# A change to a kernel

A Trainium2 kernel in raw Bass. Each change is traced through the code before it is run; then its result is given, and at the end why.

## The inputs

From the reference program:

~~~python
D_MODEL = 1024
BATCH = 1
SEQ = 1024
DEPTH = 1
DEC_BATCH = 1
DEC_SEQ = 32
PAST_LEN = 1024
CHUNK = 64
HA = 8
DKA = 128
DVA = 128
CONV_W = 4
QK_A = HA * DKA
VA = HA * DVA
C_CONV = 2 * QK_A + VA
HB = 8
DHB = 64
WB = HB * DHB
BAND_CHUNKS = 8
BAND_PAST = BAND_CHUNKS * CHUNK
REL_MIN = -(CHUNK - 1)
REL_MAX = 128
N_REL = REL_MAX - REL_MIN + 1
O_Z = C_CONV
O_B = O_Z + VA
O_A = O_B + HA
O_QKV_B = O_A + HA
O_GATE = O_QKV_B + 3 * WB
N_IN = O_GATE + 2 * D_MODEL
N_GROUPS = 4
EXP_PER_GROUP = 4
N_EXPERTS = N_GROUPS * EXP_PER_GROUP
D_EXPERT = 256
TOP_K = 2
ALPHA = (2 * DEPTH) ** 0.25
BETA_INIT = (8 * DEPTH) ** -0.25
LN_EPS = 1e-5
RMS_EPS = 1e-6
kernel_name = 'hybrid_streaming_encoder_step'
~~~

The reference program's inputs, by name, type and shape:

~~~text
x_prompt: float32 [1, 1024, 1024]
x_sample: float32 [1, 32, 1024]
c_prompt: float32 [1, 1024]
c_sample: float32 [1, 1024]
state_conv_a: float32 [1, 1, 3, 3072]
state_gdn: float32 [1, 1, 8, 128, 128]
cache_k_b: float32 [1, 1, 512, 8, 64]
cache_v_b: float32 [1, 1, 512, 8, 64]
ln_in_g: float32 [1024]
ln_in_b: float32 [1024]
w_mod: float32 [1, 1024, 6144]
b_mod: float32 [1, 6144]
w_in: float32 [1, 1024, 7696]
conv_w: float32 [1, 4, 3072]
a_log: float32 [1, 8]
dt_bias: float32 [1, 8]
gdn_norm_w: float32 [1, 128]
rel_bias: float32 [1, 8, 192]
w_up_a: float32 [1, 1024, 1024]
w_up_b: float32 [1, 512, 1024]
w_out: float32 [1, 1024, 1024]
ln1_g: float32 [1, 1024]
ln1_b: float32 [1, 1024]
w_rg: float32 [1, 1024, 4]
b_rg: float32 [1, 4]
w_re: float32 [1, 1024, 16]
b_re: float32 [1, 16]
w_gate_e: float32 [1, 16, 1024, 256]
w_up_e: float32 [1, 16, 1024, 256]
w_down_e: float32 [1, 16, 256, 1024]
ln2_g: float32 [1, 1024]
ln2_b: float32 [1, 1024]
~~~

## The kernel

This version passes the check below. Parts that the changes do not touch are left out, as marked.

~~~python
from contextlib import ExitStack
import numpy as np
import concourse.bass as bass
from concourse import mybir
F32 = mybir.dt.float32
F32R = mybir.dt.float32r
ALU = mybir.AluOpType
ACT = mybir.ActivationFunctionType
AX = mybir.AxisListType
P = 128
D = 1024
KD = D // P
PR = 1024
SR = 32
ROWS = PR + SR
TILES = PR // P + 1
# ... lines 17 to 29 left out
PAIRS = HB // 2
# ... lines 31 to 37 left out
MAXCH = 32
TCH = MAXCH + 4
RING = 4
TAB_E, TAB_S, TAB_END, TAB_N = 0, TCH, 2 * TCH, 2 * TCH + NE
# ... lines 42 to 46 left out
C_ID, C_CUM, C_ONE, C_NEG, C_M16, C_MOFF, C_CH0, C_CH1, C_BLK, C_VAL, C_SUM, C_IOTA = range(12)
# ... lines 48 to 50 left out
def rows_of(t):
    return P if t < TILES - 1 else SR
class Chain:
    def __init__(self, eng, sem, base=0):
        self.eng, self.sem, self.base, self.n = eng, sem, base, 0
# ... lines 56 to 58 left out
    def wait(self, n=None):
        self.eng.wait_ge(self.sem, self.base + (self.n if n is None else n))
    def link(self, ins):
        self.mark(ins)
        self.wait()
def flat2(ap):
    return ap.rearrange("p a b -> p (a b)")
class Core:
    def __init__(self, nc, ctx, dram):
        self.nc, self.ctx, self.d = nc, ctx, dram
# ... lines 69 to 73 left out
    def sem(self, name):
        s = self.nc.alloc_semaphore(name=name)
        self.used.append(s)
        return s
# ... lines 78 to 85 left out
def sb(nc, ctx, name, shape, dtype=F32):
    return ctx.enter_context(nc.sbuf_tensor(name, shape, dtype))
# ... lines 88 to 100 left out
def phase_entry(nc, c):
    d = c.d
    HALF = 512
# ... lines 104 to 108 left out
    TAB, FIRST, W = d["table"].shape[1], P - CH, KT * P
    INV = float(DHB) ** 0.5
    NSMALL = 16 * (2 + GROUPS)
    with ExitStack() as ctx:
# ... lines 113 to 128 left out
        mv = sb(nc, ctx, "mv", [P, TILES, 2])
        std = sb(nc, ctx, "std", [P, TILES])
        rstd = sb(nc, ctx, "rstd", [P, TILES])
        eps, warm = sb(nc, ctx, "eps", [P, 1]), sb(nc, ctx, "warm1", [P, 1])
# ... lines 133 to 138 left out
        x_in = [c.sem(f"n_xin{i}") for i in range(TILES)]
        x0_out, centred = c.sem("n_x0out"), c.sem("n_centred")
        l0_in = [c.sem(f"n_l0{i}") for i in range(2)]
        c_in, id_in, small, lanes_zero, silu_done, nega_done, m_step, m_taken, b_ready, b_taken = (
            c.sem("n_" + n) for n in ("cin", "idin", "small", "lanes", "silu", "nega", "mstep", "mtaken", "bready", "btaken"))
        colsT, cols, stat_done, std_done, xn, turned, xT_in, hx_done, hT_done, wba_split = (
            c.sem("n_" + n) for n in ("colsT", "cols", "stat", "std", "xn", "turned", "xTin", "hx", "hT", "wba"))
        ch_in, rest_in, sx_done, hi_done, s_split = (c.sem("n_" + n) for n in ("chin", "restin", "sx", "hi", "ssplit"))
        tab_in, tab_made, tab_out = (c.sem("n_" + n) for n in ("tabin", "tabmade", "tabout"))
        dchain, eps_set, ba_T, g_raw, g_high, g_split = (
            c.sem("n_" + n) for n in ("chain", "eps", "baT", "graw", "ghigh", "gsplit"))
        with nc.Block() as block:
            @block.sync
            def _(sp):
# ... lines 153 to 156 left out
                def x_tile(t):
                    sp.dma_start(x[t][0:rows_of(t), :], d["x"][t * P:t * P + rows_of(t), :]).then_inc(x_in[t], 16)
# ... lines 159 to 162 left out
                sp.dma_start(c.consts[:, C_ID:C_ID + 1, :], d["consts"][:, C_ID:C_ID + 1, :]).then_inc(id_in, 16)
# ... lines 164 to 171 left out
                sp.dma_start(c.consts[:, C_CH1:C_CH1 + 1, :], d["consts"][:, C_CH1:C_CH1 + 1, :]).then_inc(ch_in, 16)
# ... lines 173 to 178 left out
                bias = d["b_mod"].rearrange("(n c) -> n c", c=HALF)
                for j in range(GROUPS):
                    sp.dma_start(mod[j * LANE:(j + 1) * LANE, :], bias[j].partition_broadcast(LANE)).then_inc(small, 16)
# ... lines 182 to 187 left out
                for lo, hi in ((C_ID + 1, C_CH1), (C_CH1 + 1, NCONST)):
                    sp.dma_start(c.consts[:, lo:hi, :], d["consts"][:, lo:hi, :]).then_inc(rest_in, 16)
# ... lines 190 to 192 left out
                for t in range(TILES):
# ... lines 194 to 196 left out
                    sp.wait_ge(xn, t + 1)
                    sp.dma_start(d["x0"][t * P:t * P + rows_of(t), :], x[t][0:rows_of(t), :]).then_inc(x0_out, 16)
                sp.wait_ge(tab_out, 16)
                for h in range(HB):
                    row = d["table"][h, 0:W]
                    sp.dma_start(d["toeplitz"][h], bass.AP(row.tensor, row.offset, [[1, P], [1, W]])).then_inc(c.toep, 16)
# ... lines 203 to 205 left out
            def _(act):
# ... lines 207 to 209 left out
                act.wait_ge(eps_set, 1)
                def keep(t):
                    act.wait_ge(turned, t + 1)
                    act.activation(xT[:, :, t * P:t * P + rows_of(t)], ps[t % 2][:, :, 0:rows_of(t)], ACT.Copy).then_inc(xT_in, 1)
                act.activation(warm[:, :], eps[:, :], ACT.Sqrt)
                def spread(t):
                    act.wait_ge(stat_done, t + 1)
                    act.activation(std[0:rows_of(t), t:t + 1], mv[0:rows_of(t), t, 1:2], ACT.Sqrt,
                                   bias=eps[0:rows_of(t), :]).then_inc(std_done, 1)
# ... lines 219 to 221 left out
                def shifted(k, lo, hi, s):
                    return act.activation(xT[:, k, lo:hi], xT[:, k, lo:hi], ACT.Identity,
                                          bias=modc[:, 0, k, s:s + 1], scale=modc[:, 1, k, s:s + 1])
# ... lines 225 to 237 left out
                for k in range(KD):
                    if k == KD // 2:
                        keep(TILES - 1)
                        act.wait_ge(xT_in, TILES)
                        for q in range(KD):
                            last = shifted(q, PR, ROWS, 1)
                        last.then_inc(sx_done, 1)
# ... lines 245 to 258 left out
            def _(pe):
                def turn(t):
                    rows = rows_of(t)
                    pe.wait_ge(xn, t + 1)
# ... lines 263 to 306 left out
            def _(dve):
# ... lines 308 to 311 left out
                dve.memset(eps[:, :], LN_EPS).then_inc(eps_set, 1)
                def norm(t):
                    r, xt = rows_of(t), x[t]
                    dve.wait_ge(x_in[t], 16)
# ... lines 316 to 319 left out
                    dve.bn_aggr(mv[0:r, t, :], stats[0:r, :]).then_inc(stat_done, 1)
# ... lines 321 to 330 left out
                    dve.scalar_tensor_tensor(out=xt[0:r, :], in0=xt[0:r, :], scalar=rstd[0:r, t:t + 1], in1=l0[0:r, 1, :],
                                             op0=ALU.mult, op1=ALU.add).then_inc(xn, 1)
# ... lines 333 to 349 left out
                for k in range(KD):
# ... lines 351 to 356 left out
                    if k in BY_SCALAR:
                        dve.wait_ge(hi_done, BY_SCALAR.index(k) + 1)
# ... lines 359 to 373 left out
def phase_deltanet(nc, c):
# ... lines 375 to 380 left out
    HALF = 16
    BS = 2 * HALF
    RPB = P // BS
    QB, KB, VB, ZB = range(4)
# ... lines 385 to 412 left out
        return sum(sum(slot_steps(h, n)) for n in range(SLOTS))
# ... lines 414 to 429 left out
    with ExitStack() as ctx:
# ... lines 431 to 468 left out
        s = {n: c.sem("g_" + n) for n in (
# ... lines 470 to 474 left out
        full = [c.sem(f"g_full{g}") for g in range(NGRP)]
        free = [c.sem(f"g_free{g}") for g in range(NGRP)]
# ... lines 477 to 498 left out
        def weights_split(eng, w):
            if w in by_vector:
                eng.wait_ge(s["w_split_v"], by_vector.index(w) + 1)
            else:
                eng.wait_ge(s["w_split"], by_pool.index(w) + 1)
        with nc.Block() as block:
            @block.sync
            def _(sp):
# ... lines 507 to 527 left out
                for h in range(-1, HA):
# ... lines 529 to 546 left out
                    sp.dma_start(d["ya"][h], yat[:, 0:ROWS]).then_inc(s["y_out"], 16)
                sp.dma_start(d["tail"], c.tail[:, :, :, :]).then_inc(s["tail_out"], 16)
                sp.wait_ge(s["S_out"], 32 * HA)
                sp.wait_ge(s["y_out"], 16 * HA)
                sp.wait_ge(s["tail_out"], 16)
            @block.scalar
            def _(act):
# ... lines 554 to 584 left out
                def tap(a, b):
                    act.wait_ge(s["pj_taken"], 2 + NJ * (jobs.index((a, b)) + 1))
                    if a > 0:
                        last = "T_V" if b == VB else "QK"
                        act.wait_ge(full[NGRP - 1], use[a - 1, last, NGRP - 1] + 1)
                        if b == QB:
                            act.wait_ge(s["eq"], a)
                    act.activation(f[b][:, 0:CONVW], raw[b][:, 0:CONVW], ACT.Copy,
                                   scale=cw[:, a, b, 0:1]).then_inc(s["tap"], 1)
# ... lines 594 to 597 left out
                def square(a):
                    act.wait_ge(s["actv"], 3 * a + 2)
                    act.activation(sqq[:, :], f[QB][:, :], ACT.Square).then_inc(s["sq"], 1)
                def prep(a):
# ... lines 602 to 621 left out
                    act.activation(col[:, 1, :], col[:, 0, :], ACT.Sqrt).then_inc(s["rk"], 1)
# ... lines 623 to 664 left out
                act.activation(y[:, 2, :, :], y[:, 2, :, :], ACT.Exp, scale=-1.0).then_inc(s["y_act"], 1)
                act.wait_ge(s["y_act"], 2)
                act.activation(y[:, 2, :, :], y[:, 2, :, :], ACT.Ln, bias=c.one[:, :]).then_inc(s["y_act"], 1)
# ... lines 668 to 680 left out
                for h in range(-1, HA):
# ... lines 682 to 697 left out
                    for i, stage in enumerate(A2):
# ... lines 699 to 718 left out
                        if h >= 0 and stage == "B2":
                            act.wait_ge(s["ms"], h + 1)
                            act.activation(ssq[:, 2, :], ssq[:, 1, :], ACT.Sqrt).then_inc(s["rms"], 1)
# ... lines 722 to 726 left out
            def _(pool):
# ... lines 728 to 733 left out
                def blocks(a):
                    pool.wait_ge(s["x_raw"], a + 1)
                    pool.memset(X[:, HALF:BS, 0:HALF], 0.0).then_inc(s["x_off"], 1)
                    pool.wait_ge(s["x_in"], 2 * (a + 1))
# ... lines 738 to 753 left out
            def _(pe):
# ... lines 755 to 802 left out
                def norms(a):
                    pe.wait_ge(s["sq"], a + 1)
# ... lines 805 to 919 left out
            def _(dve):
                st = Chain(dve, s["chain"])
                def tap(a, b, k):
                    if k == 1:
                        dve.wait_ge(s["tap"], 3 * a + (KB, QB, VB).index(b) + 1)
# ... lines 925 to 959 left out
                def prep(a):
# ... lines 961 to 1002 left out
                    for b in range(2):
                        m = X[:, b * HALF:(b + 1) * HALF, b * HALF:(b + 1) * HALF]
                        dve.tensor_tensor(m, m, c1c[:, b * HALF:(b + 1) * HALF].unsqueeze(2).to_broadcast([P, HALF, HALF]),
                                          ALU.mult).then_inc(s["x_in"], 1)
# ... lines 1007 to 1010 left out
                    dve.wait_ge(s["x_in"], 2 * (a + 1))
# ... lines 1012 to 1033 left out
                def second(h, a, name):
# ... lines 1035 to 1074 left out
                    if name == "BT":
                        dve.wait_ge(s["o_taken"], NCHUNK * (h + 1) + 2)
                        if h > 0:
                            dve.wait_ge(s["y_out"], 16 * h)
                        st.link(dve.tensor_tensor(by_tile(yat), obuf[:, :, :], obuf[:, :, :], ALU.mult))
                    if name == "B2":
# ... lines 1081 to 1083 left out
                        dve.reciprocal(ssq[:, 1, :], ssq[:, 1, :]).then_inc(s["ms"], 1)
# ... lines 1085 to 1088 left out
                    if name == "T_O":
                        dve.wait_ge(s["pj_taken"], 2 + NJ * (jobs.index((h, ZB)) + 1))
# ... lines 1091 to 1131 left out
                for i, sem in enumerate((s["pj_taken"], s["o_taken"])):
                    dve.memset(ssq[:, 0, i:i + 1], 0.0).then_inc(sem, 2)
# ... lines 1134 to 1167 left out
def phase_attention(nc, c):
    d = c.d
    W = KT * P
# ... lines 1171 to 1174 left out
    with ExitStack() as ctx:
# ... lines 1176 to 1184 left out
        bias, brev = buf("bias", [P, 2, W]), buf("brev", [P, 2, W])
# ... lines 1186 to 1189 left out
        waits, warm = buf("waits", [P, 1]), buf("exp_warm", [P, 1])
# ... lines 1191 to 1195 left out
        psy = ctx.enter_context(nc.psum_tensor("psy", [P, 512], F32))
        pj = ctx.enter_context(nc.psum_tensor("pja", [P, 512], F32))
        s = {n: c.sem("a_" + n) for n in (
# ... lines 1199 to 1208 left out
        wm_in = [c.sem(f"a_wm{i}") for i in range(RM)]
# ... lines 1210 to 1225 left out
        with nc.Block() as block:
            @block.sync
            def _(sp):
# ... lines 1229 to 1235 left out
                def tables(p):
                    if p > 0:
                        sp.wait_ge(s["bias"], 2 * p)
                    for e in range(2):
                        sp.dma_start(brev[:, e, :], d["toeplitz"][2 * p + e]).then_inc(s["bias_in"], 16)
                def cache(p):
                    if p > 0:
                        sp.wait_ge(s["y_ready"], tile(p - 1, TILES - 1))
# ... lines 1244 to 1277 left out
                for p in range(PAIRS):
                    if p == PAIRS - 1:
# ... lines 1280 to 1283 left out
                        sp.wait_ge(s["y_ready"], tile(p - 1, TILES - 1))
# ... lines 1285 to 1311 left out
            def _(act):
# ... lines 1313 to 1331 left out
                def take_v(p, j):
                    act.wait_ge(s["vt_ready"], NJ * p + j + 1)
                    if p >= 2:
                        act.wait_ge(s["y_ready"], tile(p - 2, TILES - 1))
# ... lines 1336 to 1343 left out
                def soft(p, t, e):
# ... lines 1345 to 1348 left out
                    act.activation(pr[tile(p, t) % 2][e][:, 0:nk], x[e][:, 0:nk], ACT.Exp, scale=SCALE, bias=num[:, e, 1:2],
                                   accum_out=num[:, e, 2:3]).then_inc(s["p_ready"], 1)
                def turned(p, t, e):
                    n = keys(t)[1]
                    act.wait_ge(s["pt_ready"], unit(p, t, e))
                    if t > 0 or p > 0:
                        act.wait_ge(s["y_ready"], tile(p, t) - 1)
# ... lines 1356 to 1392 left out
            def _(pe):
# ... lines 1394 to 1449 left out
                def values(p, t, vjobs):
# ... lines 1451 to 1467 left out
                    mm.then_inc(s["y_ready"], 1)
# ... lines 1469 to 1498 left out
                for p in range(PAIRS):
# ... lines 1500 to 1503 left out
                    for i in range(TILES + 2):
# ... lines 1505 to 1510 left out
                        last = p == PAIRS - 1
# ... lines 1512 to 1529 left out
            def _(dve):
# ... lines 1531 to 1534 left out
                def soft(st, p, t, e):
# ... lines 1536 to 1539 left out
                    dve.memset(waits[:, :], 0.0)
# ... lines 1541 to 1543 left out
                def norm(st, p, t, e):
# ... lines 1545 to 1549 left out
                def out(p, t):
                    r = rows_of(t)
                    dve.wait_ge(s["y_ready"], tile(p, t))
# ... lines 1553 to 1570 left out
                for p in range(PAIRS):
                    st = Chain(dve, s["chain"], PER * p)
                    dve.wait_ge(s["bias_in"], 32 * p + 32)
                    for e in range(2):
                        dve.tensor_copy(bias[:, e, :], brev[:, e, ::-1]).then_inc(s["bias"], 1)
                    dve.wait_ge(s["bias"], 2 * p + 2)
# ... lines 1577 to 1603 left out
def phase_merge(nc, c):
# ... lines 1605 to 1612 left out
    with ExitStack() as ctx:
# ... lines 1614 to 1621 left out
        w_in = [[c.sem(f"x_w{i}{h}") for h in range(2)] for i in range(2)]
        y_in = [c.sem(f"x_y{i}") for i in range(RAW_Y)]
        w_high, w_split, y_high, y_split, g_ready, g_taken, u_ready, u_taken, mixed = (c.sem("x_" + n) for n in (
# ... lines 1625 to 1749 left out
def phase_residual(nc, c):
# ... lines 1751 to 1756 left out
    with ExitStack() as ctx:
# ... lines 1758 to 1772 left out
        stats, mv = buf("stats1", [P, 12]), buf("mv1", [P, TILES, 2])
        std, rstd = buf("std1", [P, TILES]), buf("rstd1", [P, TILES])
        eps = buf("eps1", [P, 1])
        psy = [ctx.enter_context(nc.psum_tensor(f"py{i}", [P, 1024], F32)) for i in range(2)]
# ... lines 1777 to 1779 left out
        wo_high, wo_low, mix_high, mix_low = (c.sem("r_" + n) for n in ("wohigh", "wolow", "mixhigh", "mixlow"))
        x_in, x_out, h_out = ([c.sem(f"r_{n}{i}") for i in range(2)] for n in ("xin", "xout", "hout"))
        gt_in = [c.sem(f"r_gt{g}") for g in range(3)]
        gts_in, s_done, ys_in, g_ready, g_taken = (c.sem("r_" + n) for n in ("gts", "sdone", "ysin", "gready", "gtaken"))
        l1_in, r_in, y_ready, var_ready, std_ready, x1_ready, h2_ready, xT, ha, chain, rt, res, init, h_part, x_part = (
            c.sem("r_" + n) for n in ("l1", "rin", "y", "var", "std", "x1", "h2", "xT", "ha", "chain", "rt",
# ... lines 1786 to 1790 left out
        with nc.Block() as block:
            @block.sync
            def _(sp):
                def x_tile(i):
                    sp.dma_start(x0[i % 2][0:rows_at(i), :], d["x0"][place(i), :]).then_inc(x_in[i % 2], 16)
# ... lines 1796 to 1822 left out
            def _(pe):
# ... lines 1824 to 1859 left out
                for i in range(1, TILES):
# ... lines 1861 to 1866 left out
                    if i == 1:
# ... lines 1868 to 1871 left out
                        mm.then_inc(y_ready, 2)
                    else:
                        for h in range(2):
                            for k in range(KD):
                                mm = product(k, h)
                            mm.then_inc(y_ready, 1)
# ... lines 1878 to 1890 left out
            def _(act):
                def mix_up(i):
                    if i >= 3:
                        act.wait_ge(y_ready, 2 * (i - 2))
# ... lines 1895 to 1917 left out
                for i in range(TILES):
# ... lines 1919 to 1923 left out
                    act.wait_ge(var_ready, i + 1)
                    act.activation(std[0:r, i:i + 1], mv[0:r, i, 1:2], ACT.Sqrt, bias=eps[0:r, :]).then_inc(std_ready, 1)
# ... lines 1926 to 1934 left out
            def _(dve):
                st = Chain(dve, chain)
                def mix_down(i):
                    dve.wait_ge(mix_high, i)
                    if i >= 3:
                        dve.wait_ge(y_ready, 2 * (i - 2))
# ... lines 1941 to 1947 left out
                dve.memset(eps[:, :], LN_EPS).then_inc(init, 1)
# ... lines 1949 to 1955 left out
                for i in range(TILES):
                    r, s = rows_at(i), 0 if i > 0 else 1
                    xn, src = x1[i % 2], psy[i % 2] if i > 0 else ys
# ... lines 1959 to 1965 left out
                    for h in range(2):
                        cols = slice(h * 512, (h + 1) * 512)
                        if i > 0:
                            dve.wait_ge(y_ready, 2 * (i - 1) + h + 1)
                        st.link(dve.tensor_tensor(xn[0:r, cols], src[0:r, cols], gt[0:r, 0, s, cols], ALU.mult))
                        dve.wait_ge(x_in[i % 2], 16 * (i // 2 + 1))
# ... lines 1972 to 1980 left out
                    dve.bn_aggr(mv[0:r, i, :], stats[0:r, :]).then_inc(var_ready, 1)
# ... lines 1982 to 1990 left out
                    dve.wait_ge(std_ready, i + 1)
# ... lines 1992 to 2006 left out
                    dve.wait_ge(var_ready, i + 1)
# ... lines 2008 to 2028 left out
def dispatch(nc, c, psc, pso):
# ... lines 2030 to 2040 left out
    sel, before = (buf(n, [P, TILES + 1, NE]) for n in ("sel", "before"))
# ... lines 2042 to 2057 left out
    chain, e_in, e_out, sel_ready, sum_ready, cnt_ready, small, spots, rows_T, cell, picked = (
        c.sem("d_" + n) for n in ("chain", "ein", "eout", "sel", "sum", "cnt", "small", "spots", "rowsT", "cell", "picked"))
# ... lines 2060 to 2064 left out
    def first_gathers(pool):
        pool.wait_ge(cell, 1)
        for b in range(2):
# ... lines 2068 to 2070 left out
            pool.tensor_tensor(c.waits[:, 0:1], c.waits[:, 1:2], c.waits[:, 1:2], ALU.add).then_inc(c.pool_done, 1)
            pool.indirect_dma_start(c.xg[b][:, :], None, d["h2"],
                                    bass.IndirectOffsetOnAxis(ap=c.idx[b][:, 0:1], axis=0)).then_inc(c.g_in[b], 16)
    def counts_and_rows(pe, busy):
# ... lines 2075 to 2079 left out
        pe.matmul(psc[:, 0:n], c.consts[:, C_ONE, :], flat2(before[:, :, :]), start=False, stop=True).then_inc(cnt_ready, 1)
# ... lines 2081 to 2094 left out
    def route(dve, tabled, routed):
        st = Chain(dve, chain)
# ... lines 2097 to 2100 left out
        dve.memset(c.waits[:, :], 0.0).then_inc(cell, 1)
# ... lines 2102 to 2124 left out
        st.link(dve.scalar_tensor_tensor(out=flat2(z[4][:, :, :]), in0=flat2(z[5][:, :, :]), scalar=-1e30,
                                         in1=flat2(z[3][:, :, :]), op0=ALU.mult, op1=ALU.add))
# ... lines 2127 to 2172 left out
        for j in range(2):
            dve.tensor_tensor(spot[:, j, :, :], place[:, j, :].unsqueeze(2).to_broadcast([P, TILES, P]),
                              c.consts[:, C_IOTA, :].unsqueeze(1).to_broadcast([P, TILES, P]), ALU.is_equal).then_inc(spots, 1)
        iota = c.consts[0:1, C_IOTA, 0:TCH]
# ... lines 2177 to 2196 left out
        st.link(dve.scalar_tensor_tensor(out=c.dest[:, :], in0=c.dest[:, :], scalar=spare[:, 0:1], in1=pso[:, 0:TCH],
                                         op0=ALU.mult, op1=ALU.add))
# ... lines 2199 to 2203 left out
def phase_experts(nc, c):
# ... lines 2205 to 2207 left out
    with ExitStack() as ctx:
        def pair(name, shape):
            return [sb(nc, ctx, f"{name}{i}", shape) for i in range(2)]
        xg, idx, waits = c.xg, c.idx, c.waits
        xgT, ab = pair("xgT", [P, KD - KS, P]), pair("ab", [P, DE])
        xs = [[sb(nc, ctx, f"xs{i}_{n}", [P, KS, P], F32R) for n in ("high", "low")] for i in range(2)]
        ws = [[sb(nc, ctx, f"ws{i}_{n}", [P, KS, 2 * DE], F32R) for n in ("high", "low")] for i in range(2)]
        aT, ob = pair("aTx", [P, DE // P, P]), pair("ob", [P, D])
        row0 = ctx.enter_context(nc.sbuf_tensor("row0", [P, 1], mybir.dt.int32))
# ... lines 2217 to 2232 stand in the diff
        psD = ctx.enter_context(nc.psum_tensor("psD", [P, 1024], F32))
        first_loads, first_gathers, counts_and_rows, exponents, route = dispatch(nc, c, psD[:, 0:512], psD[:, 512:1024])
        tabled, routed = c.sem("e_tabled"), c.sem("e_routed")
        pswarm = ctx.enter_context(nc.psum_tensor("ps_warm", [P, 512], F32))
        def busy(pe, count):
            for _ in range(count):
                pe.matmul(pswarm[:, :], c.consts[:, C_ID, :], flat2(c.consts[:, 0:4, :]), start=True, stop=True)
        g_in, idx_ready, pdone, o_out = c.g_in, c.idx_ready, c.pool_done, [c.sem(f"e_o{i}") for i in range(2)]
        (w_high, w_low, xT, xTa, xTd, up, sgd, a, aTt, aTs, dn, od, experts_ready, init, gt_in, gt_made, picked, mixed, dest_ready) = (
            c.sem("e_" + n) for n in ("whigh", "wlow", "xT", "xTa", "xTd", "up", "sg", "a", "aT", "aTs", "dn", "od",
# ... lines 2243 to 2245 left out
        def raw(place, i):
            return c.wgu[:, bass.ds(place, 1), PIECE * i:PIECE * (i + 1), :].rearrange("p a k c -> p (a k c)")
# ... lines 2248 to 2274 left out
        with nc.Block() as block:
            @block.sync
            def _(sp):
# ... lines 2278 to 2294 left out
                with sp.Fori(1, NE // RING) as m:
                    for e in range(RING):
                        last = sp.value_load(c.table[0:1, bass.ds(RING * m + (e - RING + TAB_END), 1)], min_val=0, max_val=MAXCH)
                        sp.wait_ge(dn, last + 2)
                        i = bass.ds(RING * m + e, 1)
                        sp.dma_start(c.wgu[:, e, :, :], d["w_gu"][i].rearrange("a p k c -> p (a k) c")).then_inc(c.w_in[e], 16)
                        sp.dma_start(c.wdn[:, e, :, :], d["w_dn"][i].rearrange("a p k c -> p (a k) c")).then_inc(c.w_in[e], 16)
                        if e == 0:
                            arrived(RING - 1, 32 * m)
                        else:
                            arrived(e - 1, 32 * m + 32)
# ... lines 2306 to 2318 stand in the diff
                first_gathers(pool)
                pool.wait_ge(init, 1)
                def gather(n, b, k):
                    if not isinstance(k, int) or k > 0:
                        pool.wait_ge(pdone, k)
                    pool.wait_ge(idx_ready, n + 1)
                    pool.tensor_tensor(waits[:, 0:1], waits[:, 1:2], waits[:, 1:2], ALU.add).then_inc(pdone, 1)
                    pool.indirect_dma_start(xg[b][:, :], None, d["h2"],
                                            bass.IndirectOffsetOnAxis(ap=idx[b][:, 0:1], axis=0)).then_inc(g_in[b], 16)
                def scatter(n, b, k, seen):
# ... lines 2329 to 2332 left out
                    pool.tensor_tensor(waits[:, 0:1], waits[:, 1:2], waits[:, 1:2], ALU.add).then_inc(pdone, 1)
                    pool.indirect_dma_start(d["x1"], bass.IndirectOffsetOnAxis(ap=sidx[b][:, 0:1], axis=0), ob[b][:, :], None,
                                            compute_op=ALU.add).then_inc(o_out[b], 16)
                for b in range(2):
                    pool.indirect_dma_start(ob[b][:, :], None, d["h2"],
                                            bass.IndirectOffsetOnAxis(ap=row0[:, 0:1], axis=0)).then_inc(o_out[b], 16)
# ... lines 2339 to 2343 left out
                    gather(2 * n + 4, 0, 4 * n + 5)
                    scatter(2 * n + 1, 1, 4 * n + 6, 16 * n + 32)
                m = turns(pool)
                scatter(2 * m, 0, 4 * m + 3, 16 * m + 16)
                scatter(2 * m + 1, 1, 4 * m + 4, 16 * m + 32)
# ... lines 2349 to 2354 stand in the diff
                busy(pe, 6)
                pe.wait_ge(tabled, 1)
                def turn(n, b, k):
                    pe.wait_ge(g_in[b], 16 * k + 16)
                    pe.wait_ge(xTa, n + 1)
                    pe.wait_ge(xTd, n + 1)
                    for i in range(KD):
                        tr = pe.transpose(psT[:, i, :], xg[b][:, i * P:(i + 1) * P], c.consts[:, C_ID, :])
                    tr.then_inc(xT, 1)
                def first(n, b):
                    e = pe.value_load(c.table[0:1, bass.ds(n + TAB_E, 1)], min_val=0, max_val=NE - 1)
                    place = pe.value_load(c.table[0:1, bass.ds(n + TAB_S, 1)], min_val=0, max_val=RING - 1)
# ... lines 2367 to 2374 left out
                    for i in range(KS, KD):
                        mm = pe.matmul(psU[b][:, :], xgT[b][:, i - KS, :], c.wgu[:, bass.ds(place, 1), i, :].rearrange("p a c -> p (a c)"),
                                       start=False, stop=(i == KD - 1))
                    mm.then_inc(up, 1)
                def turn2(n, b):
                    pe.wait_ge(a, n + 3)
                    pe.wait_ge(aTs, n + 1)
                    for i in range(DE // P):
                        tr = pe.transpose(psA[:, i * P:(i + 1) * P], ab[b][:, i * P:(i + 1) * P], c.consts[:, C_ID, :])
                    tr.then_inc(aTt, 1)
                def second(n, b, k):
                    place = pe.value_load(c.table[0:1, bass.ds(n + TAB_S, 1)], min_val=0, max_val=RING - 1)
                    pe.wait_ge(aTs, n + 2)
                    pe.wait_ge(od, n + 1)
                    for h in range(2):
                        for i in range(DE // P):
                            mm = pe.matmul(psD[:, h * 512:(h + 1) * 512], aT[b][:, i, :],
                                           c.wdn[:, bass.ds(place, 1), i, h * 512:(h + 1) * 512].rearrange("p a c -> p (a c)"),
# ... lines 2393 to 2396 left out
            def _(act):
# ... lines 2398 to 2404 left out
                def split(n, b):
                    e = act.value_load(c.table[0:1, bass.ds(n + TAB_E, 1)], min_val=0, max_val=NE - 1)
                    place = act.value_load(c.table[0:1, bass.ds(n + TAB_S, 1)], min_val=0, max_val=RING - 1)
# ... lines 2408 to 2414 left out
                    act.activation(ab[b][:, :], psU[b][:, 0:DE], ACT.Silu).then_inc(sgd, 1)
                def turn2(n, b):
                    act.wait_ge(aTt, n + 3)
                    act.wait_ge(dn, n + 1)
                    act.activation(flat2(aT[b][:, :, :]), psA[:, 0:DE], ACT.Copy).then_inc(aTs, 1)
# ... lines 2420 to 2441 stand in the diff
                    dve.nop().then_inc(tabled, 1)
                    for sem, n in ((xT, 2), (xTa, 1), (xTd, 1), (up, 2), (a, 2), (aTt, 2), (aTs, 1), (dn, 2)):
                        dve.nop().then_inc(sem, n)
                def rows_ready():
                    dve.nop().then_inc(routed, 1)
                    dve.nop().then_inc(od, 1)
                def index(n, b):
                    dve.wait_ge(xT, n + 1)
# ... lines 2450 to 2455 stand in the diff
                    dve.tensor_scalar(flat2(gt[:, :, :]), flat2(gt[:, :, :]), 1.0 / ALPHA, None, ALU.mult).then_inc(gt_made, 1)
                    dve.wait_ge(gt_made, 1)
                    dve.tensor_tensor(gt[:, 1, :], gt[:, 1, :], gt[:, 0, :], ALU.subtract).then_inc(gt_made, 1)
                    dve.wait_ge(gt_made, 2)
                def turn(n, b, k):
# ... lines 2461 to 2463 left out
                    index(n + 2, b)
                def split(n, b):
                    place = dve.value_load(c.table[0:1, bass.ds(n + TAB_S, 1)], min_val=0, max_val=RING - 1)
# ... lines 2467 to 2475 left out
                def second(n, b, k):
                    dve.wait_ge(od, n + 1)
                    dve.tensor_copy(wcol[:, 0:1], c.weights[:, bass.ds(n, 1)]).then_inc(picked, 1)
                    dve.tensor_copy(wcol[:, 1:2], c.second[:, bass.ds(n, 1)]).then_inc(picked, 1)
# ... lines 2480 to 2484 left out
                    dve.wait_ge(o_out[b], 16 * k + 16)
                    dve.tensor_copy(sidx[b][:, :], c.dest[:, bass.ds(n, 1)]).then_inc(dest_ready, 1)
                    dve.scalar_tensor_tensor(out=ob[b][:, :], in0=psD[:, :], scalar=wcol[:, 0:1], in1=mix[:, :],
                                             op0=ALU.mult, op1=ALU.mult).then_inc(od, 1)
                walk(dve, split, turn, first, nothing, second, gates)
# ... lines 2490 to 2498 stand in the diff
                        for i in range(2):
                            st.mark(dve.bn_stats(stats[0:r, i * 6:i * 6 + 6], xn[0:r, i * 512:(i + 1) * 512]))
                        st.wait()
                        dve.bn_aggr(mv[0:r, t, :], stats[0:r, :]).then_inc(var_ready, 1)
# ... lines 2503 to 2517 stand in the diff
    k = np.zeros((P, NCONST, P), np.float32)
    k[:, C_ID] = r == col
    k[:, C_CUM] = same & (r <= col)
    k[:, C_ONE] = 1.0
    k[:, C_NEG] = np.where(same & (r <= col), 0.0, -1.0e30)
    k[:, C_M16, 0:P // 2] = r % (P // 2) == col[:, 0:P // 2]
    k[:, C_M16, P // 2:P // 2 + 32] = r % 32 == col[:, 0:32]
    k[:, C_MOFF] = same & ~blk & (col < r)
    k[:, C_CH0] = 1.0
    k[:, C_CH1] = (r >= CH) & (col >= 0)
# ... lines 2528 to 2533 stand in the diff
def layout(i):
    a = {k: np.asarray(v) for k, v in i.items()}
    w_in = a["w_in"][0]
    kpc = lambda m, *shape: m.reshape((KD, P) + shape)
    o = {}
    o["x"] = np.concatenate([a["x_prompt"][0], a["x_sample"][0]], 0)
    o["cT"] = np.stack([a["c_prompt"][0].reshape(KD, P), a["c_sample"][0].reshape(KD, P)], 2).transpose(1, 0, 2)
    o["consts"] = constants()
    o["w_mod"] = kpc(a["w_mod"][0], 12, 512).transpose(2, 1, 0, 3)
    o["b_mod"] = a["b_mod"][0]
    o["a_dt"] = np.stack([a["a_log"][0], a["dt_bias"][0]])
# ... lines 2545 to 2558 left out
    o["w_out"] = kpc(a["w_out"][0], D).transpose(1, 0, 2)
    for n in ("ln1_g", "ln1_b", "ln2_g", "ln2_b"):
        o[n] = a[n][0]
    o["w_r"] = kpc(np.concatenate([a["w_rg"][0], a["w_re"][0]], 1), NG + NE).transpose(1, 0, 2)
    o["b_r"] = np.concatenate([a["b_rg"][0], a["b_re"][0]])
    gu = np.concatenate([a["w_gate_e"][0], a["w_up_e"][0]], 2)
    o["w_gu"] = gu.reshape(NE, KD, P, 2 * DE).transpose(0, 2, 1, 3)
    o["row_id"] = (np.arange(PAD, dtype=np.float32) + 1.0).reshape(TILES, P).T
    o["w_dn"] = a["w_down_e"][0].reshape(NE, DE // P, P, D).transpose(0, 2, 1, 3)
    return {k: np.ascontiguousarray(v) for k, v in o.items()}
SCRATCH = {"gate_rows": (8 * KD, P), "x0": (ROWS, D), "ya": (HA, P, ROWS), "yb": (PAIRS, P, ROWS),
           "table": (HB, 768), "g_rows": (2, HA, PAD), "toeplitz": (HB, P, KT * P), "x1": (ROWS + P, D), "h2": (ROWS, D)}
OUTPUTS = {"gdn_p": (HA, P, P), "gdn_s": (HA, P, P), "tail": (P, HA, 3, 6), "kb_p": (PAIRS, P, BAND),
           "kb_s": (PAIRS, P, SR), "vb_p": (PAIRS, P, BAND // P, P), "vb_s": (PAIRS, SR, P), "y": (ROWS, D)}
def build(nc, d):
    with ExitStack() as ctx:
        c = Core(nc, ctx, d)
        c.consts = sb(nc, ctx, "consts", [P, NCONST, P])
# ... lines 2577 to 2579 left out
        c.slots = ctx.enter_context(nc.sbuf_tensor("slots", [P, 2, TILES], mybir.dt.int32))
        c.rows, c.weights, c.second, c.dest = (sb(nc, ctx, n, [P, TCH]) for n in (
            "slot_row_cols", "slot_weights", "slot_second", "slot_dest"))
        c.table = ctx.enter_context(nc.sbuf_tensor("table", [1, NTAB], mybir.dt.int32))
        c.toep = ctx.enter_context(nc.semaphore("toep"))
        with ExitStack() as mixers, ExitStack() as inputs:
# ... lines 2586 to 2589 left out
            with ExitStack() as part, ExitStack() as mid:
# ... lines 2591 to 2593 left out
                with ExitStack() as first:
                    c.ba = sb(nc, first, "ba", [P, TILES, 2 * HA])
                    c.run(phase_entry)
                    c.raw = [mid.enter_context(nc.sbuf_tensor(f"raw{i}", [P, PAD if i == 0 else RAW], F32, side="right"))
# ... lines 2598 to 2602 left out
            mixers.enter_context(nc.sbuf_tensor("wo_room", [P, 2 * PAIRS, ROWS], F32, side="right"))
            c.wo_at = nc.sbuf_top
            c.wo = nc.alloc_sbuf_tensor_at("wo_raw", [P, KD, D], F32, offset=c.wo_at)
            c.wo_in = ctx.enter_context(nc.semaphore("wo_in"))
# ... lines 2607 to 2609 left out
        c.lng2, c.lnb2 = (sb(nc, ctx, n, [P, D]) for n in ("l2g", "l2b"))
        c.ln_in = ctx.enter_context(nc.semaphore("l2_in"))
        with ExitStack() as part:
# ... lines 2613 to 2615 left out
            c.w_in = [ctx.enter_context(nc.semaphore(f"w_in{i}")) for i in range(RING)]
            c.xg = [sb(nc, part, f"xg{i}", [P, D]) for i in range(2)]
            c.idx = [part.enter_context(nc.sbuf_tensor(f"idx{i}", [P, 1], mybir.dt.int32)) for i in range(2)]
            c.waits = sb(nc, part, "wait_cell", [P, 3])
            c.g_in = [ctx.enter_context(nc.semaphore(f"g_in{i}")) for i in range(2)]
            c.idx_ready, c.pool_done = (ctx.enter_context(nc.semaphore(n)) for n in ("idx_ready", "pool_done"))
# ... lines 2622 to 2643 left out
~~~

## The check

Each version is built for the chip and then run in the instruction-level simulator with its race detector on. The run must end, and the outputs must be finite and agree with the reference within bounds. A version can fail by a data race, a semaphore race, a deadlock, NaN or inf, wrong values, a read of memory that it has not written, or a refusal by the build. The simulator fills memory that was never written with NaN and refuses most reads of bytes that still belong to an earlier tile.

## Change 1, to the kernel above

~~~diff
--- before.py
+++ after.py
@@ -2217,16 +2217,17 @@
         gt, mix = sb(nc, ctx, "gt2", [P, 2, D]), sb(nc, ctx, "gate_mix", [P, D])
         wcol = sb(nc, ctx, "slot_factors", [P, 2])
         sidx = [ctx.enter_context(nc.sbuf_tensor(f"sidx{i}", [P, 1], mybir.dt.int32)) for i in range(2)]
-        BY_VECTOR = (0, 4)
-        by_scalar = [t for t in range(TILES) if t not in BY_VECTOR]
+        yidx = ctx.enter_context(nc.sbuf_tensor("yidx", [P, TILES], mybir.dt.int32))
+        PAIRED = (TILES - 1) // 2
         room = c.wgu[:, :, :, :].rearrange("p r k c -> p (r k c)")
         xf, junk = [room[:, t * D:(t + 1) * D] for t in range(TILES)], [room[:, t * D:(t + 1) * D] for t in (TILES, TILES + 1)]
         stats, mv = sb(nc, ctx, "stats2", [P, 12]), sb(nc, ctx, "mv2", [P, TILES, 2])
         tot, std, rstd, neg = (sb(nc, ctx, n, [P, TILES]) for n in ("tot2", "std2", "rstd2", "neg_mean"))
         eps, warm = sb(nc, ctx, "eps2", [P, 1]), sb(nc, ctx, "warm", [P, 1])
         x_in = [c.sem(f"f_xin{i}") for i in range(TILES)]
-        all_out, summed, neg_made, squared, var_ready, std_ready, norm, y_ready, y_out, chain, eps_set = (c.sem("f_" + n) for n in (
-            "allout", "sum", "neg", "sq", "var", "std", "norm", "y", "yout", "chain", "eps"))
+        all_out, summed, neg_made, squared, var_ready, std_v, std_a, norm, rstd_ready, scaled, y_ready, y_out, bias_out, y_added, y_done, chain, eps_set, yidx_set = (
+            c.sem("f_" + n) for n in ("allout", "sum", "neg", "sq", "var", "stdv", "stda", "norm", "rstd", "scaled", "y", "yout", "bias",
+                                      "yadd", "ydone", "chain", "eps", "yidx"))
         psT = ctx.enter_context(nc.psum_tensor("psT", [P, KD, P], F32))
         psU = [ctx.enter_context(nc.psum_tensor(f"psU{i}", [P, 512], F32)) for i in range(2)]
         psA = ctx.enter_context(nc.psum_tensor("psA", [P, 512], F32))
@@ -2306,13 +2307,17 @@
                 arrived(RING - 1, 32 * (NE // RING))
                 for dst, src in ((c.lng2, d["ln2_g"]), (c.lnb2, d["ln2_b"])):
                     sp.dma_start(dst[:, :], src.partition_broadcast(P)).then_inc(c.ln_in, 16)
+                sp.wait_ge(c.ln_in, 32)
+                for t in range(TILES - 1):
+                    sp.dma_start(d["y"][t * P:(t + 1) * P, :], c.lnb2[:, :]).then_inc(bias_out, 16)
                 sp.wait_ge(all_out, 1)
                 for t in range(TILES):
                     sp.dma_start(xf[t][0:rows_of(t), :], d["x1"][t * P:t * P + rows_of(t), :]).then_inc(x_in[t], 16)
-                for t in range(TILES):
-                    sp.wait_ge(y_ready, t + 1)
-                    sp.dma_start(d["y"][t * P:t * P + rows_of(t), :], xf[t][0:rows_of(t), :]).then_inc(y_out, 16)
-                sp.wait_ge(y_out, 16 * TILES)
+                sp.wait_ge(y_ready, 1)
+                last = TILES - 1
+                sp.dma_start(d["y"][last * P:last * P + rows_of(last), :], xf[last][0:rows_of(last), :]).then_inc(y_out, 16)
+                sp.wait_ge(y_out, 16)
+                sp.wait_ge(y_added, 16 * (TILES - 1))
             @block.gpsimd
             def _(pool):
                 c.retire(pool)
@@ -2349,6 +2354,16 @@
                 pool.wait_ge(o_out[1], 16 * m + 32)
                 pool.wait_ge(g_in[0], 16 * m + 32)
                 pool.tensor_tensor(waits[:, 2:3], waits[:, 1:2], waits[:, 1:2], ALU.add).then_inc(all_out, 1)
+                pool.wait_ge(all_out, 1)
+                pool.wait_ge(yidx_set, 1)
+                pool.wait_ge(bias_out, 16 * (TILES - 1))
+                for t in range(TILES - 1):
+                    if t > 0:
+                        pool.wait_ge(y_done, t)
+                    pool.wait_ge(scaled, t + 1)
+                    pool.tensor_tensor(waits[:, 2:3], waits[:, 1:2], waits[:, 1:2], ALU.add).then_inc(y_done, 1)
+                    pool.indirect_dma_start(d["y"], bass.IndirectOffsetOnAxis(ap=yidx[:, t:t + 1], axis=0), xf[t][:, :], None,
+                                            compute_op=ALU.add).then_inc(y_added, 16)
             @block.tensor
             def _(pe):
                 counts_and_rows(pe, busy)
@@ -2420,22 +2435,34 @@
                 walk(act, split, turn, first, turn2, nothing)
                 act.wait_ge(eps_set, 1)
                 act.activation(warm[:, :], eps[:, :], ACT.Sqrt)
-                for t in range(TILES):
+                def summing(t, n):
+                    act.wait_ge(x_in[t], 16)
+                    act.activation(junk[0][:, :], xf[t][:, :], ACT.Copy, accum_out=tot[:, t:t + 1]).then_inc(summed, 1)
+                def variance(t, n):
+                    act.wait_ge(summed, n + 1)
+                    act.activation(neg[:, t:t + 1], tot[:, t:t + 1], ACT.Copy, scale=-1.0 / D).then_inc(neg_made, 1)
+                    act.wait_ge(neg_made, n + 1)
+                    act.activation(junk[1][:, :], xf[t][:, :], ACT.Square, bias=neg[:, t:t + 1],
+                                   accum_out=mv[:, t, 1:2]).then_inc(squared, 1)
+                    act.wait_ge(squared, n + 1)
+                    act.activation(std[:, t:t + 1], mv[:, t, 1:2], ACT.Sqrt, bias=eps[:, 0:1], scale=1.0 / D).then_inc(std_a, 1)
+                def root(t, n):
                     r = rows_of(t)
-                    if t in BY_VECTOR:
-                        act.wait_ge(var_ready, BY_VECTOR.index(t) + 1)
-                        act.activation(std[0:r, t:t + 1], mv[0:r, t, 1:2], ACT.Sqrt, bias=eps[0:r, 0:1]).then_inc(std_ready, 1)
-                        continue
-                    n = by_scalar.index(t)
-                    act.wait_ge(x_in[t], 16)
-                    act.activation(junk[0][0:r, :], xf[t][0:r, :], ACT.Copy, accum_out=tot[0:r, t:t + 1]).then_inc(summed, 1)
-                    act.wait_ge(summed, n + 1)
-                    act.activation(neg[0:r, t:t + 1], tot[0:r, t:t + 1], ACT.Copy, scale=-1.0 / D).then_inc(neg_made, 1)
-                    act.wait_ge(neg_made, n + 1)
-                    act.activation(junk[1][0:r, :], xf[t][0:r, :], ACT.Square, bias=neg[0:r, t:t + 1],
-                                   accum_out=mv[0:r, t, 1:2]).then_inc(squared, 1)
-                    act.wait_ge(squared, n + 1)
-                    act.activation(std[0:r, t:t + 1], mv[0:r, t, 1:2], ACT.Sqrt, bias=eps[0:r, 0:1], scale=1.0 / D).then_inc(std_ready, 1)
+                    act.wait_ge(var_ready, n + 1)
+                    act.activation(std[0:r, t:t + 1], mv[0:r, t, 1:2], ACT.Sqrt, bias=eps[0:r, 0:1]).then_inc(std_v, 1)
+                def scaling(t):
+                    act.wait_ge(rstd_ready, t + 1)
+                    act.wait_ge(norm, t + 1)
+                    act.activation(xf[t][:, :], xf[t][:, :], ACT.Copy, scale=rstd[:, t:t + 1]).then_inc(scaled, 1)
+                for n in range(PAIRED):
+                    summing(2 * n + 1, n)
+                    if n > 0:
+                        scaling(2 * n - 1)
+                    root(2 * n, n)
+                    variance(2 * n + 1, n)
+                    scaling(2 * n)
+                scaling(2 * PAIRED - 1)
+                root(2 * PAIRED, PAIRED)
             @block.vector
             def _(dve):
                 def table_ready():
@@ -2450,6 +2477,7 @@
                     dve.tensor_copy(idx[b][:, :], c.rows[:, bass.ds(n, 1)]).then_inc(idx_ready, 1)
                 dve.memset(row0[:, :], 0).then_inc(init, 1)
                 dve.memset(eps[:, :], LN_EPS / ALPHA ** 2).then_inc(eps_set, 1)
+                dve.tensor_copy(yidx[:, :], c.consts[:, C_VAL, 32:32 + TILES]).then_inc(yidx_set, 1)
                 route(dve, table_ready, rows_ready)
                 def gates():
                     dve.wait_ge(gt_in, 32)
@@ -2490,9 +2518,8 @@
                 st = Chain(dve, chain)
                 dve.wait_ge(c.ln_in, 32)
                 for t in range(TILES):
-                    r, xn = rows_of(t), xf[t]
-                    if t in BY_VECTOR:
-                        n = BY_VECTOR.index(t)
+                    r, xn, n = rows_of(t), xf[t], t // 2
+                    if t % 2 == 0:
                         dve.wait_ge(x_in[t], 16)
                         if n > 0:
                             dve.wait_ge(var_ready, n)
@@ -2503,15 +2530,18 @@
                         dve.wait_ge(var_ready, n + 1)
                         dve.scalar_tensor_tensor(out=xn[0:r, :], in0=xn[0:r, :], scalar=mv[0:r, t, 0:1], in1=c.lng2[0:r, :],
                                                  op0=ALU.subtract, op1=ALU.mult).then_inc(norm, 1)
+                        dve.wait_ge(std_v, n + 1)
                     else:
-                        dve.wait_ge(squared, by_scalar.index(t) + 1)
+                        dve.wait_ge(squared, n + 1)
                         dve.scalar_tensor_tensor(out=xn[0:r, :], in0=xn[0:r, :], scalar=neg[0:r, t:t + 1], in1=c.lng2[0:r, :],
                                                  op0=ALU.add, op1=ALU.mult).then_inc(norm, 1)
-                    dve.wait_ge(std_ready, t + 1)
-                    st.link(dve.reciprocal(rstd[0:r, t:t + 1], std[0:r, t:t + 1]))
-                    dve.wait_ge(norm, t + 1)
-                    dve.scalar_tensor_tensor(out=xn[0:r, :], in0=xn[0:r, :], scalar=rstd[0:r, t:t + 1], in1=c.lnb2[0:r, :],
-                                             op0=ALU.mult, op1=ALU.add).then_inc(y_ready, 1)
+                        dve.wait_ge(std_a, n + 1)
+                    dve.reciprocal(rstd[0:r, t:t + 1], std[0:r, t:t + 1]).then_inc(rstd_ready, 1)
+                r, xn = rows_of(TILES - 1), xf[TILES - 1]
+                dve.wait_ge(norm, TILES)
+                dve.wait_ge(rstd_ready, TILES)
+                dve.scalar_tensor_tensor(out=xn[0:r, :], in0=xn[0:r, :], scalar=rstd[0:r, TILES - 1:TILES], in1=c.lnb2[0:r, :],
+                                         op0=ALU.mult, op1=ALU.add).then_inc(y_ready, 1)
 def constants():
     r, col = np.arange(P)[:, None], np.arange(P)[None, :]
     same, blk = r // P == col // P, r // 16 == col // 16
@@ -2528,6 +2558,7 @@
     k[:, C_BLK] = same
     k[:, C_VAL, 0:TILES] = 1.0
     k[SR:, C_VAL, TILES - 1] = 0.0
+    k[:, C_VAL, 32:32 + TILES] = r + P * np.arange(TILES)[None, :]
     k[:, C_SUM] = r < col
     k[:, C_IOTA] = col + 0 * r
     return k
~~~

### Trace

**Step 1. The diff by hunk.**
- Setup: `BY_VECTOR` and `by_scalar` go. `yidx` [P, 9] int32 and `PAIRED = 4` arrive. Semaphore `std_ready` becomes `std_v`, `std_a`; `rstd_ready`, `scaled`, `bias_out`, `y_added`, `y_done`, `yidx_set` are new.
- Sync queue: eight writes of `c.lnb2` into `d["y"]`; only the last tile is stored from `xf[8]`; the ending waits change.
- Pool queue: eight accumulating scatters from `xf[t]` into `d["y"]`.
- Scalar engine: odd tiles get `summing` and `variance`, even tiles `root`, tiles 0 to 7 `scaling`.
- Vector engine: `yidx` copy; even tiles by `bn_stats`; `reciprocal` increments `rstd_ready`; only tile 8 gets the final fused operation.
- `constants`: columns 32 to 40 of `C_VAL`.

**Step 2. Names and space.** The left side of the semaphore assignment lists 18 names, and the tuple of strings also holds 18, all different. In `phase_experts` the printed lines use no `BY_VECTOR`, `by_scalar` or `std_ready` after the change. `yidx` adds 36 bytes per partition plus padding; the total cannot be formed. Net seven semaphores are added; the full count is not printed.

**Step 3. Are the indices right and written before use?** `k[:, C_VAL, 32:32 + TILES] = r + P * np.arange(TILES)[None, :]` has shape (128, 9), and column t holds 128t + p. For t = 7 the largest is 1023, inside the 1056 rows of `y`. The columns lie inside P = 128 and past 0:9, which hold the validity mask. `busy` reads constants 0 to 3 only. Other readers of `C_VAL` are not printed. The constants arrive in `phase_entry` through `rest_in`, and `route` already reads `C_IOTA` from the same transfer. The vector copy converts fp32 to int32; whole numbers up to 1151 are exact. Pool holds `pool.wait_ge(yidx_set, 1)`, which closes the order.

**Step 4. Bias rows.** `sp.wait_ge(c.ln_in, 32)` follows the two loads, each adding 16, so 32 is met only with both landed. Eight writes then cover rows 0 to 1023 and add 128 to `bias_out`. Pool waits for `16 * (TILES - 1)` = 128, the full total, so no partial completion can satisfy it. The Trainium skill's DMA page warns that an accumulate reads its destination and writes later, so another write to the same bytes in between is lost; this wait keeps the bias write out of that window. Does the new wait on the sync queue stall `all_out`? It depends only on its own loads, and Pool asks for `bias_out` after it has incremented `all_out`. No cycle.

**Step 5. Scalar and vector order by hand.**
- Trip n = 0, scalar: `summing(1,0)` needs `x_in[1]`; `root(0,0)` needs `var_ready` 1; `variance(1,0)`; `scaling(0)` needs `rstd_ready` 1 and `norm` 1.
- Vector t = 0: statistics, `var_ready` 1, `norm` 1, waits `std_v` 1 (from `root(0,0)`), reciprocal makes `rstd_ready` 1.
- Vector t = 1: `squared` 1, `norm` 2, `std_a` 1, `rstd_ready` 2.
- Trip n = 1: `summing(3,1)`, `scaling(1)` needs `rstd_ready` 2, which vector t = 1 gives without any later scalar work. `root(2,1)` needs `var_ready` 2, given by vector t = 2.
- Trip n = 3: `summing(7)`, `scaling(5)`, `root(6)` with `var_ready` 4, `variance(7)`, `scaling(6)`. After it, `scaling(7)` needs `rstd_ready` 8, then `root(8,4)` needs `var_ready` 5, from vector t = 8, which is past t = 7 by then. `std_v` reaches 5. No cycle appears.

**Step 6. Reuse on the same engines.** `stats` is overwritten at t = 2 after `dve.wait_ge(var_ready, n)` with n = 1, so the earlier `bn_aggr` has completed. `junk[0]` of `summing(3)` follows `summing(1)`, whose completion `variance(1)` awaited through `summed` 1. `junk[1]` is awaited through `squared`. `neg`, `tot` and `std` use a column per tile, and each reader on the scalar engine waits for its producer. Could the odd tile be normalised while `Square` reads it? `dve.wait_ge(squared, n + 1)` says no. `norm` and `rstd_ready` are incremented by vector alone, in tile order.

**Step 7. `scaling` in place.** It writes `xf[t]`, reads `rstd[:, t:t + 1]`, and waits for both `rstd_ready` and `norm` at t + 1. Vector never touches `xf[t]` after `norm` for t < 8. ACTIVATE with `Copy` and a [P, 1] scale is a form the Trainium skill's ScalarE page allows. The result is x·g·rstd; the bias is added in DRAM, the same sum as before. Tile 8 waits `norm` 9 and `rstd_ready` 9, then makes `y_ready` 1, which the sync queue awaits.

**Step 8. Scatters.** t = 0: `scaled` 1, the small addition makes `y_done` 1, the scatter reads `xf[0]`. t = 1: `y_done` 1 orders the second write of `waits[:, 2:3]` after the first; the first is behind `all_out` 1. t = 7: `y_done` 7, `scaled` 8. `scaled` is incremented as 0, 1, 2, ... 7: `scaling(0)`, then `scaling(1)`, `scaling(2)`, ending at 6 and 7, so count t + 1 does mean tile t. Accumulation issued from GpSimd is what the DMA page requires. The source and the index slices are [P, D] and [P, 1] with dim 0 across partitions.

**Step 9. Are the scatters racing each other or the last store?** No wait stands between scatter t and t + 1, nor between them and the store of rows 1024 to 1055. The rows are 128t to 128t + 127, each named once, so the actual bytes are disjoint. The experts' `scatter` takes a `seen` argument (16n + 32 for b = 1), whose use is left out; those rows can repeat across experts, unlike these. A detector that takes a scatter as touching the whole of `y` would object; the printed lines do not settle that. On actual addresses nothing overlaps.

**Step 10. Ending.** The sync queue waits `y_out` 16 and `y_added` 128, which is all eight scatters with 16 each, a full total. Every output row is complete before the block ends.

**Step 11. Weighing.** No cycle, unwritten read or overlapping access was found. The riskiest new access is the accumulate into `d["y"]` over the bias rows; `pool.wait_ge(bias_out, 16 * (TILES - 1))` closes it, with `scaled` closing the source. The residual risk is the unordered scatters into one DRAM tensor, whose rows are disjoint by `yidx`. The forecast is that the version will pass.

Verdict before the run: it passes the check (chance of passing: 77 in 100).

### Result

The version passed the check.

## Why change 1 passed

A near version failed with a semaphore race:

~~~text
SemaphoreRace: SP (I-17695) increments semaphore 183:f_yout from 128 to 144 and is not ordered after Pool (I-19495)'s wait for it >= 128, which can be met by Pool (I-17885) (incremented it to 16), Pool (I-17891) (incremented it to 32), Pool (I-17897) (incremented it to 48), Pool (I-17903) (incremented it to 64), Pool (I-17909) (incremented it to 80), Pool (I-17915) (incremented it to 96), Pool (I-17921) (incremented it to 112), Pool (I-17927) (incremented it to 128) and also by Pool (I-17891) (incremented it to 32), Pool (I-17897) (incremented it to 48), Pool (I-17903) (incremented it to 64), Pool (I-17909) (incremented it to 80), Pool (I-17915) (incremented it to 96), Pool (I-17921) (increm [cut]
~~~

From that version to this one:

~~~diff
--- before.py
+++ after.py
@@ -2226,7 +2226,7 @@
         eps, warm = sb(nc, ctx, "eps2", [P, 1]), sb(nc, ctx, "warm", [P, 1])
         x_in = [c.sem(f"f_xin{i}") for i in range(TILES)]
-        all_out, summed, neg_made, squared, var_ready, std_v, std_a, norm, rstd_ready, scaled, y_ready, y_out, bias_out, y_done, chain, eps_set, yidx_set = (
+        all_out, summed, neg_made, squared, var_ready, std_v, std_a, norm, rstd_ready, scaled, y_ready, y_out, bias_out, y_added, y_done, chain, eps_set, yidx_set = (
             c.sem("f_" + n) for n in ("allout", "sum", "neg", "sq", "var", "stdv", "stda", "norm", "rstd", "scaled", "y", "yout", "bias",
-                                      "ydone", "chain", "eps", "yidx"))
+                                      "yadd", "ydone", "chain", "eps", "yidx"))
         psT = ctx.enter_context(nc.psum_tensor("psT", [P, KD, P], F32))
         psU = [ctx.enter_context(nc.psum_tensor(f"psU{i}", [P, 512], F32)) for i in range(2)]
@@ -2317,5 +2317,6 @@
                 last = TILES - 1
                 sp.dma_start(d["y"][last * P:last * P + rows_of(last), :], xf[last][0:rows_of(last), :]).then_inc(y_out, 16)
-                sp.wait_ge(y_out, 16 * TILES)
+                sp.wait_ge(y_out, 16)
+                sp.wait_ge(y_added, 16 * (TILES - 1))
             @block.gpsimd
             def _(pool):
@@ -2363,5 +2364,5 @@
                     pool.tensor_tensor(waits[:, 2:3], waits[:, 1:2], waits[:, 1:2], ALU.add).then_inc(y_done, 1)
                     pool.indirect_dma_start(d["y"], bass.IndirectOffsetOnAxis(ap=yidx[:, t:t + 1], axis=0), xf[t][:, :], None,
-                                            compute_op=ALU.add).then_inc(y_out, 16)
+                                            compute_op=ALU.add).then_inc(y_added, 16)
             @block.tensor
             def _(pe):
~~~

The weak place is the counting of output DMAs, which two queues now issue. In the near version the Pool scatters and the single store on the sync queue both incremented `y_out`, 8 × 16 + 16 = 144. Its message names the fault: SP takes `f_yout` from 128 to 144 and is not ordered after Pool (I-19495)'s wait for 128, which different sets of increments can meet. Eight scatters make 128, and the message begins a second set that starts without the first scatter; its rest is cut, and likely contains the SP store.

Nothing printed orders that store against the scatters: the last wait before it is `sp.wait_ge(y_ready, 1)`, which no scatter feeds. The Pool wait is not among the printed lines, so its origin is unknown.

This version gives the scatters `.then_inc(y_added, 16)`, and the store alone increments `y_out`. The sync queue waits for `y_out` 16 and `y_added` 128, each a full total fed by one queue. The rule comes from the message; the Trainium skill's DMA page warns likewise that two DMAs in flight sharing a semaphore let an early completion fill the count.

The data stays right because `pool.wait_ge(bias_out, 16 * (TILES - 1))` puts all bias rows before any accumulate, and `pool.wait_ge(scaled, t + 1)` puts the source before each scatter. The pass was in the simulator; no chip run is shown.

The trace in hindsight. The forecast was right. The product in step 7 is written short, since `norm` first subtracts the mean and the scatter's source is (x − mean)·g·rstd. Steps 4, 8 and 10 decided it: full totals of 128 for `bias_out`, 128 for `y_added` and 16 for `y_out`, and `scaled` rising in tile order. Step 10 saw the separate totals but did not ask why two semaphores are needed where one queue scatters and another stores with no order between them; that is the danger the near version shows. Step 3 rested on left-out lines for the wait on `rest_in` before the `yidx` copy. The result settles the doubt of step 9: in this check the unordered scatters into disjoint rows of `y` raise no data race.

To carry over. When a change moves some of a semaphore's DMAs to another queue, check that every wait on it has a total which only one set of increments can reach; a semaphore for each queue, waited for at its full total, gives that.
